# A change to a kernel

A Trainium2 kernel in raw Bass. Each change is traced through the code before it is run; then its result is given, and at the end why.

## The inputs

From the reference program:

~~~python
D_MODEL = 1024
BATCH = 1
SEQ = 256
DEPTH = 1
MIX_WIDTH = D_MODEL
DIFF_WIDTH = MIX_WIDTH // 2
RET_WIDTH = MIX_WIDTH - DIFF_WIDTH
N_DIFF_HEADS = 4
DIFF_V_DIM = DIFF_WIDTH // N_DIFF_HEADS
DIFF_QK_DIM = DIFF_V_DIM // 2
N_RET_HEADS = 4
RET_V_DIM = RET_WIDTH // N_RET_HEADS
RET_QK_DIM = RET_V_DIM // 2
DIFF_QK_COLS = N_DIFF_HEADS * 2 * DIFF_QK_DIM
RET_QK_COLS = N_RET_HEADS * RET_QK_DIM
SPLIT_SIZES = (DIFF_QK_COLS, DIFF_QK_COLS, DIFF_WIDTH, RET_QK_COLS, RET_QK_COLS, RET_WIDTH, RET_WIDTH)
SPLIT_POINTS = (512, 1024, 1536, 1792, 2048, 2560)
IN_COLS = 3072
ROPE_THETA = 500000.0
ROPE_FRACTION = 4
RET_THETA = 10000.0
Q_BLOCK = 128
RET_CHUNK = 128
N_KEYS = 128
N_EXPERTS = N_KEYS * N_KEYS
PEER_HEADS = 8
PEER_TOPK = 16
PEER_KEY_DIM = 256
PEER_TOKEN_BLOCK = 128
EPS = 1e-6
CHUNK = 64
N_MEM = 256
SSD_HEADS = 16
SSD_HEAD_DIM = 64
SSD_D_INNER = SSD_HEADS * SSD_HEAD_DIM
SSD_GROUPS = 4
SSD_STATE = 128
SSD_CONV = 4
MLA_HEADS = 16
MLA_Q_RANK = 384
def setup_inputs(seed=0):
    out = dict(first_inputs(seed))
    for name, value in second_inputs(seed + 1).items():
        if name != "x":
            out[name + "_2"] = value
    return out
def setup_inputs(seed=0):
    import zlib
    import numpy as np
    out = dict(_drawn_inputs(seed))
    spreads = {}
    factors = {'diff_lambda': 4.316,
     'ret_norm_g': 2.926,
     'norm_mix_w_2': 2.935,
     'ssd_conv_b_2': 6.301,
     'ssd_norm_w_2': 4.717,
     'mla_q_norm_w_2': 8.0,
     'mla_kv_norm_w_2': 8.0,
     'norm_memx_w_2': 8.0,
     'norm_mem_w_2': 8.0,
     'norm_ffn_w_2': 4.746,
     'ffn_conv_b_2': 22.305,
     'norm_final_w_2': 7.933,
     'ssd_d_2': 4.82}
    for name, (base, spread) in spreads.items():
        noise = np.random.default_rng([zlib.crc32(name.encode()), seed]).standard_normal(out[name].shape)
        drawn = base * np.exp(spread * noise) if base else spread * noise
        out[name] = __import__('jax').numpy.asarray(drawn.astype(out[name].dtype))
    for name, factor in factors.items():
        out[name] = (out[name] * factor).astype(out[name].dtype)
    return out
~~~

## The kernel

This version passes the check below. Parts that the changes do not touch are left out, as marked.

~~~python
from contextlib import ExitStack
import numpy as np
import concourse.bass as bass
from concourse import mybir
ALU = mybir.AluOpType
ACT = mybir.ActivationFunctionType
F32 = mybir.dt.float32
F32R = mybir.dt.float32r
I32 = mybir.dt.int32
U32 = mybir.dt.uint32
AX = mybir.AxisListType.X
P = 128
T, D = 256, 1024
TT = T // P
KD = D // P
EPS = 1e-6
HD = 4
# ... lines 18 to 26 left out
NS = 3
STAGES = [("w_in", 24), ("w_out", 8), ("queries", 20), ("mem_k", 8), ("mem_v", 8), ("experts", 2 * NK),
          ("z", 8), ("dt_q", 4), ("kv_rope", 4), ("xbc", 16), ("q_up", 5), ("kv_up", 4),
          ("w_out_2", 16), ("mem_q", 8), ("mem_o", 8), ("ffn", 3 * FF)]
SLOT, _n = {}, 0
for _name, _k in STAGES:
    SLOT[_name] = _n
# ... lines 34 to 41 left out
    if _j % 4 == 0 and _j or _j == 15:
        QUERY_ORDER.append(("key", (_j - 1) // 4, 4))
QUERY_AT = {(what, 4 * b + i if what == "query" else b): n for n, (what, b, i) in enumerate(QUERY_ORDER)}
PARTS = {5: 1, 6: 1, 7: 1, 8: 3, 9: 1, 10: 2, 11: 1, 12: 3, 13: 1, 14: 2}
XBC = [8, 12, 9, 13, 10, 14, 11, 15] + list(range(8))
def _steps():
    at, source = {}, []
    def stage(name, slots):
        at[name] = len(source)
        source.extend(slots)
    x = SLOT["experts"]
    down = [x + max(0, 2 * k - 1) for k in range(NK)]
    up = [x + min(2 * k + 2, 2 * NK - 1) for k in range(NK)]
    late = [down[EARLY]]
    for k in range(EARLY, NK):
        late += down[k + 1:k + 2] + [up[k]]
    order = ["w_in", "w_out", "mem_k", "queries", "mem_v", "experts", "dt_q", "kv_rope", "z", "q_up", "kv_up", "xbc",
             "w_out_2", "mem_q", "mem_o", "ffn"]
    for name in order:
        n = dict(STAGES)[name]
        if name == "experts":
            stage("early_down", down[:EARLY])
            stage("bridge", late[:1])
            stage("early_up", up[:EARLY])
            stage("late", late[1:])
        elif name == "mem_v":
# ... lines 68 to 76 stand in the diff
            stage(name, [SLOT[name] + (k + KD) % (2 * KD) for k in range(2 * KD)])
        elif name == "queries":
            x = SLOT[name]
            q = [x + QUERY_ORDER[i][1] * 5 + QUERY_ORDER[i][2] for i in range(20)]
            values = list(range(SLOT["mem_v"], SLOT["mem_v"] + 8))
            stage(name, q[:19])
            stage("mem_v_first", values[:2])
            stage("last_keys", q[19:])
            stage("mem_v", values[2:])
        else:
            stage(name, range(SLOT[name], SLOT[name] + n))
    return at, source
STEP, SOURCE = _steps()
DVE_FIRST, DVE_LAST = STEP["early_up"] + NS, STEP["late"] + NS
def early_group(k):
    return ((k - E_FIRST) * KD + KD - 1) // CHUNKS
def early_cut(k):
    return 0 if k < E_FIRST else min(early_group(k) + 3, GROUPS)
def early_ready(g):
    return sum(early_cut(k) <= g for k in range(EARLY))
TURNS = [("attn_norm", 8), ("qk", 6), ("mem_a", 2), ("mem_b", 2), ("mix_d", 2), ("mix_r", 2), ("ffn_norm", 4), ("chosen", 2), ("norm_mix", 8),
         ("latents", 3), ("mix_h", 4), ("ssd", 4),
         ("norm_memx", 8), ("norm_ffn", 8)]
COPIES = [("w_in", 7, 5), ("mem_k", 8, 0), ("mem_v", 4, 0), ("dt_q", 1, 1), ("kv_rope", 1, 1), ("z", 4, 0),
          ("q_up", 3, 3), ("kv_up", 4, 4), ("mem_q", 4, 4)]
def _bases():
# ... lines 103 to 107 left out
        if name in ("qk", "chosen"):
            at, av = at + (n + 1) // 2, av + n // 2
    copy, ca, cv = {}, 0, 0
    for name, a, v in COPIES:
        copy[name] = (ca, cv)
        ca, cv = ca + a, cv + v
    return turn, copy
TURN, COPY = _bases()
SPLIT, _n = {}, 0
for _name, _k in [("attn_norm", 8), ("mem_a", 4), ("mem_b", 4), ("mix_d", 4), ("mix_r", 4), ("ffn_norm", 8), ("w_query", 16), ("norm_mix", 8), ("latents", 5),
                  ("mix_h", 8), ("mla_out", 8), ("ssd", 8), ("norm_memx", 8), ("norm_ffn", 8)]:
    SPLIT[_name] = _n
    _n += _k
LOW, _n = {}, 0
for _name, _k in [("attn_norm", 8), ("mem_a", 4), ("mem_b", 4), ("mix_d", 4), ("mix_r", 4), ("ffn_norm", 8), ("norm_mix", 8), ("latents", 5), ("mix_h", 8),
                  ("mla_out", 8), ("ssd", 8), ("norm_memx", 8), ("norm_ffn", 8)]:
    LOW[_name] = _n
    _n += _k
UP = [("q_up", c, 3, k) for c in range(3) for k in range(3)] + [("kv_up", c, 2, k) for c in range(4) for k in range(2)]
CB_AT = {4: 0, 5: 1, 8: 2, 9: 3}
XS_AT = {12: (0, 0, 7), 13: (1, 0, 3)}
OUT_AT = {6: 0, 10: 1, 14: 2}
HALF_AT, AHEAD = (1, 2, 4, 5, 7, 8, 10, 12, 14), 3
HALVES = [(0, 0), (1, 0), (2, 0), (0, 1), (1, 1), (2, 1)] + [(k, t) for k in range(3, KD) for t in range(TT)]
USE = {"experts": 0, "w_out_2": 1, "mem_o": 2, "ffn": 3}
RAW_AT = [(4, 0), (5, 0), (6, 0), (7, 0), (0, 0), (1, 0), (2, 0), (3, 0)]
# ... lines 134 to 140 stand in the diff
def shape_constants():
    f = np.float32
    pos = np.arange(T, dtype=f)
    rot = 16
    inv = np.power(f(500000.0), -np.arange(rot // 2, dtype=f) * f(2.0) / f(rot)).astype(f)
    ret = (f(1.0) / np.power(f(10000.0), np.linspace(0.0, 1.0, 32, dtype=f))).astype(f)
    mla = (f(1.0) / np.power(f(10000.0), np.arange(0, 32, 2, dtype=f) / f(32))).astype(f)
    by_token = lambda a: a.reshape(TT, P, -1).transpose(1, 0, 2).reshape(P, -1)
    a1, a2 = pos[:, None] * inv[None], pos[:, None] * ret[None]
    i, j = np.arange(T)[None, :], np.arange(T)[:, None]
    parts = [
        ("ident", np.eye(P)),
        ("iota", np.broadcast_to(np.arange(P), (P, P))),
        ("cos_d", by_token(np.cos(a1))), ("sin_d", by_token(np.sin(a1))),
        ("cos_r", by_token(np.cos(a2))), ("sin_r", by_token(np.sin(a2))),
        ("inv_m", np.broadcast_to(mla, (P, 16))),
        ("later", by_token(np.maximum(i - j, 0))),
        ("earlier", by_token(np.maximum(j - i, 0))),
        ("tri", by_token((j <= i))),
        ("mask", by_token(np.where(i // 64 <= j // 64, 0.0, NEG))),
    ]
    at, n = {}, 0
    for name, a in parts:
        at[name] = (n, n + a.shape[1])
        n += a.shape[1]
    return np.concatenate([np.asarray(a, f) for _, a in parts], axis=1), at
# ... lines 167 to 181 left out
AREA = dict(
    x_scaled=(24576, 26624), squares=(26624, 27648),
    proj=(0, 6144), qk_t=(6144, 9216), decay=(9216, 11264), gate_r=(11264, 12288), e_diff=(12288, 13312),
    a_diff=(13312, 13824), at_diff=(13824, 14336), o_diff=(14336, 15360), p_ret=(15360, 17408),
# ... lines 186 to 198 left out
def two_blocks(nc, weights, consts, cols_in, rows_in, x_in, mem_in, pos_in, out):
    with ExitStack() as ctx:
# ... lines 201 to 222 left out
        sm = sb("sm", [P, 2, 16])
        rope = sb("rope", [P, 130])
        pos_i = sb("pos_i", [P, TT], I32)
        bank = ctx.enter_context(nc.psum_tensor("bank", [P, 8, 512], F32))
# ... lines 227 to 253 left out
        qk_t = area("qk_t", "p (b t) -> p b t", t=T)
        decay = area("decay", "p (h j i) -> p h j i", h=HD, j=TT)
        gate_r = area("gate_r", "p (t c) -> p t c", t=TT)
        e_diff = area("e_diff", "p (b k) -> p b k", k=T)
        a_diff = area("a_diff", "p (b k) -> p b k", b=2)
        at_diff = area("at_diff", "p (b k q) -> p b k q", b=2, k=2)
        o_diff = area("o_diff", "p (t c) -> p t c", t=TT)
        p_ret = area("p_ret", "p (h j i) -> p h j i", h=HD, j=TT)
# ... lines 262 to 291 left out
        s = {name: ctx.enter_context(nc.semaphore(name)) for name in (
# ... lines 293 to 298 left out
            "diff_scores", "diff_shift", "diff_exp", "diff_mixed", "diff_turned", "diff_t_copied", "diff_out", "diff_out_copied", "in_rotated", "gains_turned", "gains_copied", "head_summed", "head_gated", "head_squared", "head_factor", "ret_centered", "head_mixed",
            "ret_scores", "ret_decayed", "ret_out", "ret_out_copied",
# ... lines 301 to 375 left out
        def _(pe):
# ... lines 377 to 380 left out
            def both(pair, *index):
                return [x[index] for x in pair]
# ... lines 383 to 498 left out
                if half == 1:
                    mm.then_inc(s["spent"], 1)
            def diff_pair(p, to):
                pe.wait_ge(s["in_rotated"], (2, 2, 4, 4, 8, 8)[p])
                for b in (2 * p, 2 * p + 1):
                    for t in range(TT):
                        x = proj[:, t, b * P:(b + 1) * P] if b < 8 else proj[:, t, 1536 + (b - 8) * P:1536 + (b - 7) * P]
                        at = (b % 2) * T + t * P
                        mm = pe.transpose(bank[:, to, at:at + P], x, ident)
                mm.then_inc(s["turned"], 1)
            for i in range(8):
                in_unit(i)
            pe.wait_ge(s["rows_loaded"], 16)
            for i in range(5):
                g = row("diff_g") if i == 0 else row("ret_g")[:, (i - 1) * P:i * P]
                mm = pe.matmul(bank[:, 5, i:i + 1], g, ident[:, 0:1], start=True, stop=True)
            mm.then_inc(s["gains_turned"], 1)
            for i in range(8, 20):
                in_unit(i)
            pe.wait_ge(s["gains_copied"], 1)
            diff_pair(0, 4)
            diff_pair(1, 5)
            for i in range(20, 24):
                in_unit(i)
            pe.wait_ge(s["decay_arg"], HD)
            diff_pair(2, 6)
# ... lines 525 to 541 stand in the diff
                    pe.wait_ge(s["diff_out_copied"], u)
                for k in range(2):
                    mm = pe.transpose(bank[:, 6, k * P:(k + 1) * P], a_diff[:, u % 2, k * P:(k + 1) * P], ident)
                mm.then_inc(s["diff_turned"], 1)
            def diff_out(u):
                h, t = units[u]
                pe.wait_ge(s["diff_t_copied"], u + 1)
                for k in range(2):
                    mm = pe.matmul(bank[:, 6, T:T + P], at_diff[:, u % 2, k, :],
                                   proj[:, k, 1024 + h * P:1024 + (h + 1) * P], start=(k == 0), stop=(k == 1))
                mm.then_inc(s["diff_out"], 1)
# ... lines 553 to 564 stand in the diff
            def half_turn(name, source, bank0):
                for p in range(2):
                    for b in (2 * p, 2 * p + 1):
                        for t in range(TT):
# ... lines 569 to 582 stand in the diff
                    for j in range(TT):
                        mm = pe.matmul(bank[:, 6 + t, h * P:(h + 1) * P], p_ret[:, h, j, t * P:(t + 1) * P],
                                       proj[:, j, 2048 + h * P:2048 + (h + 1) * P], start=(j == 0), stop=(j == 1))
                mm.then_inc(s["ret_out"], 1)
            diff_pair(4, 4)
            diff_pair(5, 5)
            in_unit(42)
            pe.wait_ge(s["copied_act"], 5)
            pe.wait_ge(s["copied_dve"], 5)
            pe.wait_ge(s["norm_scaled"], SCALED["mem"])
            half_turn("mem_a", lambda b, t: mem[:, t, b * P:(b + 1) * P], 0)
            pe.wait_ge(s["turned_out_act"], TURN["qk"][1] + 3)
# ... lines 595 to 612 stand in the diff
                    for h in range(2):
                        mm = product(bank[:, 2 * t + h, :], both(h_t, every, k, slice(t * P, (t + 1) * P)),
                                     both(w_parts, every, n % NS, slice(h * 512, (h + 1) * 512)),
                                     start=(k == 0), stop=(k == KD - 1))
                        if k == KD - 1 and 2 * t + h < 3:
                            mm.then_inc(s["mixer_half"], 1)
                mm.then_inc(s["spent"], 1)
            def mem_key(j):
                n = KEY_SLOT[j]
                if j >= 2:
                    pe.wait_ge(s["copied_act"], COPY["mem_k"][0] + j - 1)
                wait_slot(pe, n)
                for k in range(KD):
                    mm = product(bank[:, 4 + j % 2, 0:T], both(w_parts, every, n % NS, slice(k * P, (k + 1) * P)),
                                 both(mem_t, every, k, slice(0, T)), start=(k == 0), stop=(k == KD - 1))
                mm.then_inc(s["spent"], 1)
            low("mem_b", 3)
            pe.wait_ge(s["head_mixed"], 1)
            half_turn("mix_d", lambda b, t: mix[:, t, b * P:(b + 1) * P], 0)
            mem_key(0)
            pe.wait_ge(s["copied_act"], 7)
# ... lines 634 to 645 stand in the diff
                    pe.wait_ge(s["norm_scaled"], SCALED["ffn"])
                    turn("ffn_norm", lambda b, t: x_scaled[:, t, b * P:(b + 1) * P], KD)
            def values(i):
                c, n = i // 4, VALUE_SLOT[i]
                if i % 4 == 0:
                    pe.wait_ge(s["keys_copied"], 6 + 2 * c)
                wait_slot(pe, n)
                for half in range(2):
                    k = 2 * (i % 4) + half
                    for t in range(TT):
                        mm = product(bank[:, 4 + 2 * c + t, :], both(mem_t, every, k, slice(t * P, (t + 1) * P)),
                                     both(w_parts, every, n % NS, slice(half * 512, (half + 1) * 512)),
                                     start=(k == 0), stop=(k == KD - 1))
                mm.then_inc(s["spent"], 1)
            for i, (what, b, at) in enumerate(QUERY_ORDER):
                n = QUERY_SLOT[i]
                if i == 19:
                    values(0)
                    values(1)
                if what == "query":
                    j = 4 * b + at
                    if j >= 3:
                        pe.wait_ge(s["split_dve"], j - 2)
                    wait_slot(pe, n)
                    for k in range(KD):
                        if j == 0:
# ... lines 672 to 675 left out
                else:
                    pe.wait_ge(s["split_dve"], 4 * b + 4)
                    if b == 0:
                        pe.wait_ge(s["copied_act"], COPY["mem_k"][0] + 8)
# ... lines 680 to 754 left out
            X = STEP["late"] - 1
# ... lines 756 to 797 left out
            def up(i):
# ... lines 799 to 806 left out
                elif i == 2:
# ... lines 808 to 836 left out
            def cb_product(g):
                if g == 0:
                    pe.wait_ge(s["cum_copied"], 1)
                elif g == 2:
# ... lines 841 to 885 left out
            def out_turn(pair, to):
                pe.wait_ge(s["mla_out_copied"], pair + 1)
                for b in (2 * pair, 2 * pair + 1):
# ... lines 889 to 1014 left out
            def mem_q(j):
# ... lines 1016 to 1018 left out
                elif j >= 4:
# ... lines 1020 to 1143 left out
        def _(act):
            done = [0]
            def link(ins):
                done[0] += 1
                ins.then_inc(s["act_done"], 1)
                act.wait_ge(s["act_done"], done[0])
# ... lines 1150 to 1154 left out
            def hi_parts(upto):
                for n in range(made[0], upto):
                    width = DTQ if 0 <= n - STEP["dt_q"] < 4 else KVR if 0 <= n - STEP["kv_rope"] < 4 else 512
                    if width < 512:
                        k = n % NS
                        act.wait_ge(loaded[k], 16 * (n // NR + 1))
                        act.wait_ge(s["spent"], n - (NS - 1))
                        nc.scalar.copy(used(w_hi[:, k, :], width), used(ring[:, k, :], width)).then_inc(s["hi_made"], 1)
                    elif n < NS:
                        act.wait_ge(loaded[n], 16)
                        nc.scalar.copy(w_hi[:, n, :], ring[:, n, :]).then_inc(s["hi_made"], 1)
                    else:
                        hi_part(n, n % NS, 16 * (n // NR + 1))
                made[0] = max(made[0], upto)
# ... lines 1169 to 1252 left out
            def decay_exp(h):
                act.wait_ge(s["decay_arg"], h + 1)
                nc.scalar.activation(decay[:, h, :, :], decay[:, h, :, :], ACT.Exp).then_inc(s["decay_exp"], 1)
            def in_copied(c):
                act.wait_ge(s["spent"], STEP["w_in"] + 4 * (c + 1))
                if c == 0:
                    act.wait_ge(s["norm_factor"], NORMS["attn"] + 1)
                nc.scalar.mul(proj[:, 0, c * 512:(c + 1) * 512], bank[:, 2 * (c % 2), :], rstd[:, 2:3]).then_inc(s["copied_act"], 1)
            def diff_evac(p, at):
                act.wait_ge(s["turned"], TURN["qk"][0] + p + 1)
                nc.scalar.copy(qk_t[:, 2 * p:2 * p + 2, :], bank[:, at, :].rearrange("p (b t) -> p b t", t=T)).then_inc(s["turned_out_act"], 1)
            hi_parts(4 + NS)
            in_copied(0)
            decay_exp(0)
            hi_parts(6 + NS)
            decay_exp(1)
            hi_parts(8 + NS)
            in_copied(1)
            decay_exp(2)
            hi_parts(10 + NS)
            diff_evac(0, 4)
            hi_parts(11 + NS)
            decay_exp(3)
            hi_parts(12 + NS)
            in_copied(2)
            diff_evac(2, 6)
            def diff_exp(u):
                act.wait_ge(s["diff_shift"], u + 1)
                for m in range(2):
                    b = bank[:, 4 + u % 2, m * T:(m + 1) * T]
                    ins = nc.scalar.activation(b, b, ACT.Exp, bias=sm[:, u % 2, m:m + 1], scale=0.125,
                                               accum_out=sm[:, u % 2, 2 + m:3 + m])
                ins.then_inc(s["diff_exp"], 1)
            diff_exp(0)
            for u in range(8):
                if u + 1 < 8:
                    diff_exp(u + 1)
                hi_parts(13 + u + NS)
                act.wait_ge(s["diff_turned"], u + 1)
                if u >= 2:
                    act.wait_ge(s["diff_out"], u - 1)
                nc.scalar.copy(at_diff[:, u % 2, :, :], bank[:, 6, 0:T].rearrange("p (k q) -> p k q", k=2))\
                    .then_inc(s["diff_t_copied"], 1)
                if u in (2, 6):
                    in_copied(3 + u // 4)
            diff_evac(4, 4)
            stat = area("stat")
            hi_parts(21 + NS)
            act.wait_ge(s["diff_out_copied"], 8)
            def diff_squares(t):
                for h in range(HD):
                    ins = nc.scalar.activation(mix[:, t, h * P:(h + 1) * P], o_diff[:, t, h * P:(h + 1) * P], ACT.Square,
                                               accum_out=stat[:, 4 * t + h:4 * t + h + 1])
                return ins
            diff_squares(0)
            turned_hi("mem_a", mem_t, 4, lambda b: col("mem_g", b), bank0=0)
            diff_squares(1).then_inc(s["head_squared"], 1)
            hi_parts(22 + NS)
            act.wait_ge(s["head_mean"], 1)
            nc.scalar.activation(stat[:, 16:24], stat[:, 8:16], ACT.Sqrt).then_inc(s["head_root"], 1)
            hi_parts(23 + NS)
            turned_hi("mem_b", mem_t, 4, lambda b: col("mem_g", 4 + b), bank0=0, first=4)
            act.wait_ge(s["head_factor"], 1)
            for t in range(TT):
                for h in range(HD):
                    ins = nc.scalar.mul(mix[:, t, h * P:(h + 1) * P], o_diff[:, t, h * P:(h + 1) * P], stat[:, 24 + 4 * t + h:25 + 4 * t + h])
            ins.then_inc(s["head_mixed"], 1)
            act.wait_ge(s["spent"], STEP["w_in"] + 24)
            for t in range(TT):
                nc.scalar.activation(gate_r[:, t, :], bank[:, 2 + t, :], ACT.Silu, scale=rstd[:, 2 + t:3 + t]).then_inc(s["copied_act"], 1)
            turned_hi("mix_d", h_t, 4, lambda b: stat[:, 96:97], bank0=0)
            hi_parts(25 + NS)
            act.wait_ge(s["ret_centered"], 1)
            for h in range(HD):
                ins = nc.scalar.activation(area("squares")[:, h * P:(h + 1) * P], o_ret[:, 0, h * P:(h + 1) * P], ACT.Square,
                                           accum_out=stat[:, 32 + h:33 + h])
            ins.then_inc(s["head_squared"], 1)
            def mem_k_copied(j):
                act.wait_ge(s["spent"], KEY_SLOT[j] + 1)
                nc.scalar.copy(mk_first[:, j, :], bank[:, 4 + j % 2, 0:T]).then_inc(s["copied_act"], 1)
            mem_k_copied(0)
            hi_parts(26 + NS)
            act.wait_ge(s["head_mean"], 2)
            nc.scalar.activation(stat[:, 48:56], stat[:, 40:48], ACT.Sqrt).then_inc(s["head_root"], 1)
            hi_parts(27 + NS)
            act.wait_ge(s["head_factor"], 2)
            for h in range(HD):
# ... lines 1340 to 1360 stand in the diff
            hi_parts(KEY_SLOT[6] + 1 + NS)
            mem_k_copied(6)
            turned_hi("ffn_norm", h_t, 4, lambda b: col("ffn_g", 4 + b), first=4, skip=4)
            hi_parts(KEY_SLOT[7] + 1 + NS)
            mem_k_copied(7)
            for i, (what, b, at) in enumerate(QUERY_ORDER):
                n = QUERY_SLOT[i]
                hi_parts(n + 1 + NS)
                act.wait_ge(s["spent"], n + 1)
                if what == "query":
                    nc.scalar.copy(pq_t[0][:, 4 * b + at, :], bank[:, (4 * b + at) % 3, 0:T]).then_inc(s["split_act"], 1)
                else:
                    for t in range(TT):
                        nc.scalar.copy(keys[:, t, b, :], bank[:, 4 + 2 * (b % 2) + t, :]).then_inc(s["keys_copied"], 1)
            for c in range(2):
                n = VALUE_SLOT[4 * c + 3] + 1
                hi_parts(n + NS)
                act.wait_ge(s["spent"], n)
                for t in range(TT):
                    nc.scalar.copy(mv_first[:, t, c * 512:(c + 1) * 512], bank[:, 4 + 2 * c + t, :])\
                        .then_inc(s["copied_act"], 1)
            act.wait_ge(s["copied_act"], COPY["mem_v"][0] + 4)
            act.dma_start(mem_kv[:, 0, :], area("mk_first")).then_inc(s["mem_kv_stored"], 16)
            act.dma_start(mem_kv[:, 1, :], area("mv_first")).then_inc(s["mem_kv_stored"], 16)
            def gelu_early(k):
                hi_parts(STEP["early_down"] + k + 1 + NS)
# ... lines 1387 to 1429 left out
            X = STEP["late"] - 1
# ... lines 1431 to 1550 left out
            def out_hi(pair, at):
                act.wait_ge(s["o_turned"], pair + 1)
                for b in (2 * pair, 2 * pair + 1):
# ... lines 1554 to 1630 left out
            def mem_exp(u):
                act.wait_ge(s["mem_shift"], u + 1)
                b = bank[:, 4 + u % 2, 0:T]
                nc.scalar.activation(b, b, ACT.Exp, bias=sm[:, u % 2, 0:1], scale=late[:, 2 + u % 2:3 + u % 2],
                                     accum_out=sm[:, u % 2, 1:2]).then_inc(s["mem_exp"], 1)
# ... lines 1636 to 1723 left out
        def _(dve):
            v = nc.vector
            done = [0]
            def link(ins):
                done[0] += 1
                ins.then_inc(s["dve_done"], 1)
                dve.wait_ge(s["dve_done"], done[0])
# ... lines 1731 to 1805 left out
            def rotate(x1, x2, cos, sin, tmp):
                v.tensor_tensor(tmp(0), x1, cos, ALU.mult)
                v.tensor_tensor(tmp(1), x2, sin, ALU.mult)
                v.tensor_tensor(tmp(2), x2, cos, ALU.mult)
                link(v.tensor_tensor(tmp(3), x1, sin, ALU.mult))
                v.tensor_tensor(x1, tmp(0), tmp(1), ALU.subtract)
                link(v.tensor_tensor(x2, tmp(2), tmp(3), ALU.add))
# ... lines 1813 to 1831 left out
            v.tensor_reduce(lam[:, 0:2], lt, AX, ALU.add).then_inc(s["lambda_products"], 1)
# ... lines 1833 to 1865 left out
                dve.wait_ge(s["spent"], STEP["w_in"] + 4 * (c + 1))
                if c == 0:
                    dve.wait_ge(s["norm_factor"], NORMS["attn"] + 1)
                v.tensor_scalar(proj[:, 1, c * 512:(c + 1) * 512], bank[:, 2 * (c % 2) + 1, :], rstd[:, 3:4], None, ALU.mult).then_inc(s["copied_dve"], 1)
            def both_copied(c):
                dve.wait_ge(s["copied_dve"], c + 1)
                dve.wait_ge(s["copied_act"], c + 1)
            def diff_evac(p, at):
                dve.wait_ge(s["turned"], TURN["qk"][0] + p + 1)
                v.tensor_copy(qk_t[:, 2 * p:2 * p + 2, :], bank[:, at, :].rearrange("p (b t) -> p b t", t=T)).then_inc(s["turned_out_dve"], 1)
            decay_arg(0)
            in_copied(0)
            both_copied(0)
            for t in range(TT):
                rotated(0, t, 0, 8, 8, "cos_d", "sin_d")
            decay_arg(1)
            decay_arg(2)
            dve.wait_ge(s["gains_turned"], 1)
            v.tensor_copy(stat[:, 96:101], bank[:, 5, 0:5]).then_inc(s["gains_copied"], 1)
            in_copied(1)
            both_copied(1)
            for t in range(TT):
                rotated(1, t, 0, 8, 8, "cos_d", "sin_d")
            decay_arg(3)
            diff_evac(1, 5)
            in_copied(2)
            diff_evac(3, 4)
            def diff_shift(u):
                dve.wait_ge(s["diff_scores"], 2 * u + 2)
                link(v.tensor_reduce(sm[:, u % 2, 4:6], bank[:, 4 + u % 2, :].rearrange("p (m k) -> p m k", m=2), AX, ALU.max))
                v.tensor_scalar(sm[:, u % 2, 0:2], sm[:, u % 2, 4:6], -0.125, None, ALU.mult).then_inc(s["diff_shift"], 1)
            def diff_mixed(u):
                dve.wait_ge(s["diff_exp"], u + 1)
                if u >= 2:
                    dve.wait_ge(s["diff_turned"], u - 1)
                b, tmp = bank[:, 4 + u % 2, :], e_diff[:, u % 2, :]
                link(v.reciprocal(sm[:, u % 2, 6:8], sm[:, u % 2, 2:4]))
                link(v.tensor_scalar(sm[:, u % 2, 8:9], sm[:, u % 2, 7:8], lam[:, 5:6], None, ALU.mult))
                link(v.tensor_scalar(tmp, b[:, T:2 * T], sm[:, u % 2, 8:9], None, ALU.mult))
                v.scalar_tensor_tensor(out=a_diff[:, u % 2, :], in0=b[:, 0:T], scalar=sm[:, u % 2, 6:7],
                                       in1=tmp, op0=ALU.mult, op1=ALU.add).then_inc(s["diff_mixed"], 1)
            def out_copied(u):
                h, t = u // 2, u % 2
                dve.wait_ge(s["diff_out"], u + 1)
                v.tensor_copy(o_diff[:, t, h * P:(h + 1) * P], bank[:, 6, T:T + P]).then_inc(s["diff_out_copied"], 1)
            diff_shift(0)
            diff_mixed(0)
            for u in range(8):
                if u:
                    out_copied(u - 1)
                if u + 1 < 8:
                    diff_shift(u + 1)
                if u in (3, 7):
                    in_copied(3 + u // 4)
                if u == 3:
                    both_copied(3)
                if u in (3, 4, 5, 6):
                    rotated(3, (u - 3) // 2, 4 * ((u - 3) % 2), 4 * ((u - 3) % 2) + 4, 32, "cos_r", "sin_r")
                if u + 1 < 8:
                    diff_mixed(u + 1)
            out_copied(7)
            diff_evac(5, 5)
            def ret_decayed(h):
                dve.wait_ge(s["ret_scores"], h + 1)
                dve.wait_ge(s["decay_exp"], h + 1)
                v.scalar_tensor_tensor(out=p_ret[:, h, :, :].rearrange("p j i -> p (j i)"), in0=bank[:, 4 + h % 2, :],
                                       scalar=0.125, in1=decay[:, h, :, :].rearrange("p j i -> p (j i)"),
                                       op0=ALU.mult, op1=ALU.mult).then_inc(s["ret_decayed"], 1)
# ... lines 1934 to 1946 left out
            ret_decayed(0)
            ret_decayed(1)
            turned_lo("mem_a", mem_t, 4, lambda b: col("mem_g", b), bank0=0)
            head_mean(0)
            ret_decayed(2)
            ret_decayed(3)
            head_factor(0)
            turned_lo("mem_b", mem_t, 4, lambda b: col("mem_g", 4 + b), bank0=0, first=4)
            dve.wait_ge(s["ret_out"], HD)
            heads = lambda a: a.rearrange("p (h c) -> p h c", c=P)
            for t in range(TT):
                v.tensor_reduce(stat[:, 64 + 4 * t:68 + 4 * t], heads(bank[:, 6 + t, :]), AX, ALU.add)
# ... lines 1959 to 1962 left out
            for t in range(TT):
                v.tensor_tensor(heads(o_ret[:, t, :]), heads(bank[:, 6 + t, :]),
                                stat[:, 72 + 4 * t:76 + 4 * t].unsqueeze(2).broadcast_to([P, HD, P]), ALU.subtract).then_inc(s["ret_centered"], 1)
# ... lines 1966 to 1968 left out
            link(v.tensor_reduce(stat[:, 36:40], heads(sq), AX, ALU.add))
# ... lines 1970 to 1975 left out
            head_factor(1)
            x = heads(mix[:, 1, 512:1024])
            v.tensor_tensor(x, x, stat[:, 60:64].unsqueeze(2).broadcast_to([P, HD, P]), ALU.mult).then_inc(s["head_mixed"], 1)
            turned_lo("mix_r", h_t, 4, lambda b: stat[:, 97 + b:98 + b], bank0=6, first=4)
            def trig_arg():
                BIG = 12582912.0
                ang, turns = rope[:, 2:34], rope[:, 34:66]
                dve.wait_ge(s["pos_loaded"], 16)
                link(v.tensor_copy(rope[:, 0:2], pos_i[:, :]))
                for t in range(TT):
                    link(v.tensor_scalar(ang[:, t * 16:t * 16 + 16], const("inv_m"), rope[:, t:t + 1], None, ALU.mult))
                for i, shift in enumerate((0.0, 0.25)):
                    r_ = rope[:, 66 + 32 * i:98 + 32 * i]
                    link(v.tensor_scalar(turns, ang, 0.15915494309189535, shift, ALU.mult, ALU.add))
                    link(v.tensor_scalar(turns, turns, BIG, None, ALU.add))
                    link(v.tensor_scalar(turns, turns, BIG, None, ALU.subtract))
                    link(v.scalar_tensor_tensor(out=r_, in0=turns, scalar=-6.28125, in1=ang, op0=ALU.mult, op1=ALU.add))
                    link(v.scalar_tensor_tensor(out=r_, in0=turns, scalar=-0.0019340515136718750, in1=r_, op0=ALU.mult, op1=ALU.add))
                    link(v.scalar_tensor_tensor(out=r_, in0=turns, scalar=-1.2556659146e-06, in1=r_, op0=ALU.mult, op1=ALU.add))
                    if i:
                        link(v.tensor_scalar(r_, r_, 1.5707963267948966, None, ALU.add))
                    link(v.tensor_scalar(r_, r_, 3.1415925, -3.1415925, ALU.min, ALU.max))
                signal("trig_arg")
            for t in range(TT):
                for h in range(2):
# ... lines 2001 to 2007 stand in the diff
            norm(NORMS["ffn"], xres)
            turned_lo("ffn_norm", h_t, KD, lambda b: col("ffn_g", b))
            dve.wait_ge(s["gain_row_loaded"], 16)
            v.tensor_tensor(mix_gain[:, :], mix_gain[:, :], col("mix_g", 0, 8), ALU.mult).then_inc(s["mix_gain"], 1)
            vals = area("vals", "p (g c) -> p g c", c=TOPK)
            idx = area("idx", "p (g c) -> p g c", c=TOPK).bitcast(U32)
            spare = area("spare")
            sets = keys.rearrange("p t b (i c) -> p (t b i) c", c=NK)
            cand = area("cand", "p (g c) -> p g c", c=256)
            pairs = vals.rearrange("p (g s) c -> p g s c", s=2)
            best = area("best", "p (g c) -> p g c", c=TOPK)
            pos = area("pos", "p (g c) -> p g c", c=TOPK).bitcast(U32)
            def top16(values, top, index, rest):
                link(v.max(top[:, 0:8], values))
                v.max_index(index[:, 0:8], top[:, 0:8], values)
                link(v.match_replace(rest, top[:, 0:8], values, -3.0e38))
                link(v.max(top[:, 8:16], rest))
                v.max_index(index[:, 8:16], top[:, 8:16], rest)
            def choose(part):
                u, i = part // 3, part % 3
                b, t, h = u // 4, u % 4 // 2, u // 4 * 2 + u % 2
                g = t * PH + h
                if i < 2:
                    dve.wait_ge(s["keys_copied"], 2 * b + t + 1)
                    top16(sets[:, 2 * g + i, :], vals[:, 2 * g + i, :], idx[:, 2 * g + i, :], spare[:, i * NK:(i + 1) * NK])
# ... lines 2033 to 2083 left out
            for t in range(TT):
                for f, ch in enumerate(("hi", "lo")):
# ... lines 2086 to 2089 left out
                    link(v.tensor_reduce(chosen[:, 2 * f + t, :], eq, AX, ALU.add))
            for t in range(TT):
                bt = best[:, 8 * t:8 * t + 8, :]
                dve.wait_ge(s["gate_exp"], t + 1)
                link(v.tensor_reduce(gst[:, 16 + t * 8:24 + t * 8], bt, AX, ALU.add))
# ... lines 2095 to 2150 left out
            X = STEP["late"] - 1
# ... lines 2152 to 2237 left out
            def mix_lo(pair):
                dve.wait_ge(s["split_act"], SPLIT["mix_h"] + 2 * pair + 2)
                for b in (2 * pair, 2 * pair + 1):
                    v.scalar_tensor_tensor(out=h_t[1][:, b, :], in0=bank[:, pair, (b % 2) * T:(b % 2 + 1) * T], scalar=col("mix_g", b),
# ... lines 2242 to 2244 left out
            tmp = lambda i: squares[:, i * 256:(i + 1) * 256].rearrange("p (h c) -> p h c", c=16)
            def rope_products(t):
# ... lines 2247 to 2250 left out
                v.tensor_tensor(tmp(0), x1, w16(cos(t)), ALU.mult)
                v.tensor_tensor(tmp(1), x2, w16(sin(t)), ALU.mult)
                v.tensor_tensor(tmp(2), x2, w16(cos(t)), ALU.mult)
                link(v.tensor_tensor(tmp(3), x1, w16(sin(t)), ALU.mult))
            def rope_sums(t):
                v.tensor_tensor(qh(t)[:, :, 64:80], tmp(0), tmp(1), ALU.subtract)
                link(v.tensor_tensor(qh(t)[:, :, 80:96], tmp(2), tmp(3), ALU.add))
# ... lines 2258 to 2275 left out
            def masked(h):
# ... lines 2277 to 2283 left out
                for t in range(TT):
                    ins = v.tensor_reduce(m_max[:, 2 * (h % 2) + t:2 * (h % 2) + t + 1],
                                          b[:, t * P:t * P + (t + 1) * P], AX, ALU.max, negate=True)
# ... lines 2287 to 2317 left out
            def out_lo(pair, at):
                dve.wait_ge(s["split_act"], SPLIT["mla_out"] + 2 * pair + 2)
                for b in (2 * pair, 2 * pair + 1):
# ... lines 2321 to 2414 left out
            def mem_shift(u):
                dve.wait_ge(s["mem_scores"], u + 1)
                link(v.tensor_reduce(sm[:, u % 2, 3:4], bank[:, 4 + u % 2, 0:T], AX, ALU.max))
                v.tensor_scalar(sm[:, u % 2, 0:1], sm[:, u % 2, 3:4], late[:, 4 + u % 2:5 + u % 2], None, ALU.mult).then_inc(s["mem_shift"], 1)
            def mem_scaled(u):
# ... lines 2420 to 2422 left out
                link(v.reciprocal(sm[:, u % 2, 2:3], sm[:, u % 2, 1:2]))
                v.tensor_scalar(e_x[:, u % 2, :], bank[:, 4 + u % 2, 0:T], sm[:, u % 2, 2:3], None, ALU.mult).then_inc(s["mem_scaled"], 1)
# ... lines 2425 to 2510 left out
def lay_out(i):
# ... lines 2512 to 2539 left out
    order = [panels(a["w_in"][0]), deep(a["w_out"][0]), queries,
# ... lines 2541 to 2579 left out
~~~

## The check

Each version is built for the chip and then run in the instruction-level simulator with its race detector on. The run must end, and the outputs must be finite and agree with the reference within bounds. A version can fail by a data race, a semaphore race, a deadlock, NaN or inf, wrong values, a read of memory that it has not written, or a refusal by the build. The simulator fills memory that was never written with NaN and refuses most reads of bytes that still belong to an earlier tile. The race detector takes semaphore waits and drains, with what follows from them, as order. Queue order serves between TensorE's matmuls and transposes, except in the row-tile case below; on another engine it does not order a compute instruction's write after an earlier compute instruction's read, whatever the distance. It also counts as data races, when nothing orders them, two engines on one PSUM bank and 32-partition quadrant, reads included; two matmuls from different row tiles of one tiling mode into one bank and quadrant; and two Pool instructions in which different Q7 cores both read or both write the same 16 partitions, the cores being counted from each operand's start partition. A wait on an engine's compute instruction covers its earlier compute instructions. Most reads of SBUF or PSUM bytes last written under another tensor's name are refused, padding included.

## Change 1, to the kernel above

~~~diff
--- before.py
+++ after.py
@@ -68,9 +68,11 @@
             continue
         elif name == "w_out":
             stage("mem_k_first", [SLOT["mem_k"]])
-            stage(name, range(SLOT[name], SLOT[name] + n))
+            stage("w_out", range(SLOT[name], SLOT[name] + 4))
+            stage("mem_k_second", [SLOT["mem_k"] + 1, SLOT["mem_k"] + 2])
+            stage("w_out_late", range(SLOT[name] + 4, SLOT[name] + n))
         elif name == "mem_k":
-            stage(name, range(SLOT[name] + 1, SLOT[name] + n))
+            stage(name, range(SLOT[name] + 3, SLOT[name] + n))
         elif name == "xbc":
             stage(name, [SLOT[name] + j for j in XBC])
         elif name == "w_out_2":
@@ -134,7 +136,8 @@
 FIRST_AT = [(4, 0), (5, 0), (6, 0), (7, 0), (2, 0), (2, T), (3, 0), (3, T)]
 SCALED = {"mem": 2, "ffn": 4, "mix": 6}
 QUERY_SLOT = [STEP["queries"] + i for i in range(19)] + [STEP["last_keys"]]
-KEY_SLOT = [STEP["mem_k_first"]] + [STEP["mem_k"] + i for i in range(7)]
+KEY_SLOT = [STEP["mem_k_first"]] + [STEP["mem_k_second"] + i for i in range(2)] + [STEP["mem_k"] + i for i in range(5)]
+OUT_SLOT = [STEP["w_out"] + i for i in range(4)] + [STEP["w_out_late"] + i for i in range(4)]
 VALUE_SLOT = [STEP["mem_v_first"] + i for i in range(2)] + [STEP["mem_v"] + i for i in range(6)]
 MEMX_AT = [(0, 0), (1, 0), (4, 0), (5, 0), (6, 0), (7, 0), (2, 0), (3, 0)]
 NORMS = {"attn": 0, "mem": 1, "ffn": 2, "final1": 3, "mix": 4, "memx": 5, "ffn2": 6, "final2": 7}
@@ -525,17 +528,15 @@
             pe.wait_ge(s["turned_out_act"], TURN["qk"][1] + 1)
             diff_pair(3, 4)
             units = [(h, t) for h in range(HD) for t in range(TT)]
-            def diff_scores(u):
+            def diff_scores(u, m):
                 h, t = units[u]
-                if u >= 2:
+                r = slice(m * 64, m * 64 + 64)
+                if m == 1:
+                    pe.wait_ge(s["diff_scores"], 2 * u + 1)
+                elif u >= 2:
                     pe.wait_ge(s["diff_mixed"], u - 1)
-                for m in range(2):
-                    r = slice(m * 64, m * 64 + 64)
-                    mm = pe.matmul(bank[:, 4 + u % 2, m * T:(m + 1) * T], qk_t[r, h, t * P:(t + 1) * P],
-                                   qk_t[r, 4 + h, :], start=True, stop=True)
-                    mm.then_inc(s["diff_scores"], 1)
-                    if m == 0:
-                        pe.wait_ge(s["diff_scores"], 2 * u + 1)
+                pe.matmul(bank[:, 4 + u % 2, m * T:(m + 1) * T], qk_t[r, h, t * P:(t + 1) * P],
+                          qk_t[r, 4 + h, :], start=True, stop=True).then_inc(s["diff_scores"], 1)
             def diff_turn(u):
                 pe.wait_ge(s["diff_mixed"], u + 1)
                 if u:
@@ -553,12 +554,15 @@
             in_unit(24)
             pe.wait_ge(s["turned_out_act"], TURN["qk"][1] + 2)
             pe.wait_ge(s["turned_out_dve"], TURN["qk"][2] + 2)
-            diff_scores(0)
+            diff_scores(0, 0)
             in_unit(25)
+            diff_scores(0, 1)
             for u in range(len(units)):
                 if u + 1 < len(units):
-                    diff_scores(u + 1)
+                    diff_scores(u + 1, 0)
                 in_unit(26 + 2 * u)
+                if u + 1 < len(units):
+                    diff_scores(u + 1, 1)
                 diff_turn(u)
                 in_unit(27 + 2 * u)
                 diff_out(u)
@@ -569,14 +573,16 @@
                             at = (b % 2) * T + t * P
                             mm = pe.transpose(bank[:, bank0 + p, at:at + P], source(b, t), ident)
                     mm.then_inc(s["turned"], 1)
-            def ret_scores(h):
-                r = slice((h % 2) * 64, (h % 2) * 64 + 64)
-                if h >= 2:
-                    pe.wait_ge(s["ret_decayed"], h - 1)
+            def ret_scores(pair):
+                if pair:
+                    pe.wait_ge(s["ret_decayed"], 2 * pair)
                 for j in range(TT):
-                    mm = pe.matmul(bank[:, 4 + h % 2, j * T:(j + 1) * T], qk_t[r, 10 + h // 2, j * P:(j + 1) * P],
-                                   qk_t[r, 8 + h // 2, :], start=True, stop=True)
-                mm.then_inc(s["ret_scores"], 1)
+                    for e in range(2):
+                        r = slice(e * 64, e * 64 + 64)
+                        mm = pe.matmul(bank[:, 4 + e, j * T:(j + 1) * T], qk_t[r, 10 + pair, j * P:(j + 1) * P],
+                                       qk_t[r, 8 + pair, :], start=True, stop=True)
+                        if j == 1:
+                            mm.then_inc(s["ret_scores"], 1)
             def ret_out(h):
                 pe.wait_ge(s["ret_decayed"], h + 1)
                 for t in range(TT):
@@ -595,18 +601,16 @@
             pe.wait_ge(s["turned_out_dve"], TURN["qk"][2] + 3)
             ret_scores(0)
             in_unit(43)
-            ret_scores(1)
             pe.wait_ge(s["diff_out_copied"], 8)
             for h in range(HD):
                 in_unit(44 + h)
                 ret_out(h)
-                if h + 2 < HD:
-                    ret_scores(h + 2)
                 if h == 1:
+                    ret_scores(1)
                     low("mem_a", 3)
                     half_turn("mem_b", lambda b, t: mem[:, t, 512 + b * P:512 + (b + 1) * P], 0)
             def out_slot(k, ready):
-                n = STEP["w_out"] + k
+                n = OUT_SLOT[k]
                 wait_slot(pe, n)
                 low(ready, k % 4)
                 for t in range(TT):
@@ -634,12 +638,14 @@
             low("mix_d", 3)
             for k in range(4):
                 out_slot(k, "mix_d")
+            mem_key(1)
             pe.wait_ge(s["head_mixed"], 3)
             half_turn("mix_r", lambda b, t: mix[:, t, 512 + b * P:512 + (b + 1) * P], 6)
+            mem_key(2)
             for k in range(4, KD):
                 out_slot(k, "mix_r")
             low("mix_r", 3)
-            for j in range(1, 8):
+            for j in range(3, 8):
                 mem_key(j)
                 if j == 5:
                     pe.wait_ge(s["mixer_added"], 2 * TT)
@@ -1340,21 +1346,25 @@
                 x = mix[:, 0, 512 + h * P:512 + (h + 1) * P]
                 ins = nc.scalar.mul(x, x, stat[:, 56 + h:57 + h])
             ins.then_inc(s["head_mixed"], 1)
-            hi_parts(28 + NS)
+            hi_parts(KEY_SLOT[1] + NS)
+            mem_k_copied(1)
             turned_hi("mix_r", h_t, 4, lambda b: stat[:, 97 + b:98 + b], bank0=6, first=4)
+            hi_parts(KEY_SLOT[2] + NS)
             nc.scalar.activation(warm_1[:, :], ident[:, 0:1], ACT.Sqrt)
-            hi_parts(STEP["w_out"] + KD - 1 + NS)
+            hi_parts(OUT_SLOT[4] + NS)
+            mem_k_copied(2)
+            hi_parts(OUT_SLOT[7] + NS)
             for t in range(TT):
                 act.wait_ge(s["mixer_added"], 2 * t + 2)
                 nc.scalar.activation(squares, xres[:, t, :], ACT.Square, accum_out=ssq[:, t:t + 1]).then_inc(s["norm_summed"], 1)
                 act.wait_ge(s["norm_summed"], 2 * NORMS["ffn"] + t + 1)
-                hi_parts(KEY_SLOT[1] + NS + t)
+                hi_parts(KEY_SLOT[3] + NS + t)
             act.wait_ge(s["norm_mean"], NORMS["ffn"] + 1)
             nc.scalar.activation(rstd[:, 0:2], ssq[:, 2:4], ACT.Sqrt).then_inc(s["norm_rooted"], 1)
-            mem_k_copied(1)
+            mem_k_copied(3)
             act.wait_ge(s["norm_factor"], NORMS["ffn"] + 1)
             nc.scalar.mul(x_scaled[:, 0, :], xres[:, 0, :], rstd[:, 2:3]).then_inc(s["norm_scaled"], 1)
-            for j in range(2, 6):
+            for j in range(4, 6):
                 hi_parts(KEY_SLOT[j] + 1 + NS)
                 mem_k_copied(j)
             turned_hi("ffn_norm", h_t, 4, lambda b: col("ffn_g", b))
@@ -2001,7 +2011,7 @@
                     if 2 * t + h < 3:
                         dve.wait_ge(s["mixer_half"], 2 * t + h + 1)
                     else:
-                        dve.wait_ge(s["spent"], STEP["w_out"] + KD)
+                        dve.wait_ge(s["spent"], OUT_SLOT[7] + 1)
                     v.tensor_tensor(xres[:, t, h * 512:(h + 1) * 512], xres[:, t, h * 512:(h + 1) * 512],
                                     bank[:, 2 * t + h, :], ALU.add).then_inc(s["mixer_added"], 1)
             dve.wait_ge(s["mixer_added"], 2 * TT)
~~~

### Trace

1. The hunks in order.
 - `_steps`: stage order becomes `mem_k_first`, four `w_out`, `mem_k_second` (two), `w_out_late` (four), five `mem_k`.
 - `KEY_SLOT` is rebuilt, `OUT_SLOT` is new.
 - `diff_scores(u, m)`: one half per call, banks 4 and 5, semaphores `diff_scores` and `diff_mixed`.
 - Its calls are now split around `in_unit`.
 - `ret_scores(pair)`: two heads, banks 4 and 5, semaphores `ret_scores` and `ret_decayed`; its calls move.
 - `out_slot` takes `OUT_SLOT[k]`.
 - `mem_key(1)` and `mem_key(2)` move ahead of the last four `out_slot` calls.
 - ACT: `hi_parts` bounds change, and `mem_k_copied(1)` and `(2)` move earlier.
 - DVE: the last mixer wait becomes `OUT_SLOT[7] + 1`.

2. Slot numbers. `w_in` is 0..23, `mem_k_first` 24, `w_out` 25..28, `mem_k_second` 29 and 30, `w_out_late` 31..34, `mem_k` 35..39, and `queries` starts at 40. The sources are `mem_k` +0, then +1 and +2, then +3..+7, so each panel appears once and the total of 16 is unchanged. `KEY_SLOT` = 24, 29, 30, 35..39 and `OUT_SLOT` = 25..28, 31..34.
 PE consumes `mem_key(0)` 24, `out_slot` 0..3 at 25..28, `mem_key(1)` 29, `mem_key(2)` 30, `out_slot` 4..7 at 31..34, `mem_key(3..7)` 35..39. This is ascending, so `spent` still counts slots. Any other use of `STEP["w_out"]` or `STEP["mem_k"]` lies in left-out lines.

3. `diff_scores`: do the two halves, which are different row tiles in one bank, stay ordered? Half 0 uses partitions 0..63 and half 1 uses 64..127, both into bank `4 + u % 2`. Half 1 begins with `pe.wait_ge(s["diff_scores"], 2 * u + 1)`. The issue order is (0,0), (0,1), (1,0), (1,1), giving increments 1, 2, 3, 4. For u=0 the wait is for 1, for u=1 for 3, and for u=7 for 15, each reached by the matching half 0. Half 0 for u≥2 waits `diff_mixed >= u-1`, so DVE has finished with the bank. DVE's `2 * u + 2` still means both halves. Row tiles are therefore separated by a semaphore, which the Trainium skill's PSUM page asks for between row tiles in one bank.

4. Does splitting around `in_unit` form a cycle? Half (u+1, 1) now follows `in_unit(26+2u)`, slot 13+u. ACT's `diff_exp(u+1)` waits for that half, so the hi part of slot 13+u must be made earlier. Before the loop, `hi_parts(12 + NS)` makes slots up to 14; trip u-1 makes up to 14+u. For u=0 slot 13 is ready; for u=3 slot 16 is made by trip 2 (up to 17); for u=6 slot 19 by trip 5 (up to 20). Bank reuse in `in_unit(32)` (column block 4, banks 0 and 1) depends on block 2, copied before ACT's and DVE's loops. `in_unit(40)`, at u=7, has no score half behind it. The `in_unit` evacuations use banks 0..3, away from 4 and 5. No cycle appears.

5. `ret_scores(pair)`. Order: j=0 e=0 bank 4, j=0 e=1 bank 5, j=1 e=0 bank 4 (+1), j=1 e=1 bank 5 (+1). Could two row tiles meet in one bank? e=0 always goes to bank 4 with partitions 0..63 and e=1 to bank 5 with 64..127, so each bank sees a single row tile. Head h = 2·pair+e gives bank `4 + h % 2`, `qk_t[10 + h // 2]` and `qk_t[8 + h // 2]`, matching DVE's `ret_decayed(h)`. The count reaches h+1 with both j halves of that head written, since matmuls complete in program order by the tensor-engine page of the Trainium skill. Every group is one matmul with start set, so clearing the bank's bits destroys no open sum.
 Before pair 0 the third evacuations of `diff_pair(4,4)` and `(5,5)` are awaited on ACT and DVE, so both banks are free. Pair 1 waits `ret_decayed >= 2`, covering the reads of both banks.

6. Does moving pair 1 after `ret_out(1)` stall? `ret_out(1)` waits `ret_decayed >= 2`, and DVE issues `ret_decayed(0)` and `(1)` consecutively, needing only counts 1 and 2 from pair 0. DVE then does `turned_lo("mem_a")`, which rests on ACT and an earlier `half_turn`. `ret_decayed(2)` needs 3, given by pair 1, which PE issues before `low("mem_a", 3)`. `in_unit(45)`, slot 22, has its hi part from `hi_parts(13 + u + NS)` at u=7 (slots up to 22). PE proceeds to `ret_out(2)` and `(3)`, satisfied by counts 3 and 4.

7. `mem_key(1)` and `(2)`. Bank 5 for j=1 was last read by `ret_decayed(3)`, awaited by `ret_out(3)`. For j=2, bank 4, the wait is `copied_act >= 7 + 1`, the increment of `mem_k_copied(0)`. j=3 waits 9, which is copy 1; j=4 waits 10, copy 2. `mem_t` is complete because `low("mem_b", 3)` precedes `mem_key(0)`. `half_turn("mix_r")` uses banks 6 and 7, `out_slot` 0..3, so nothing collides with 4 and 5.

8. ACT's hi parts against PE; making slot n needs `spent >= n - 2`.
 - `hi_parts(29+3)`: up to 31, needs spent 29, after `out_slot(3)`; the hi parts of 25..28 exist by `hi_parts(26 + NS)`, and 29 by `27 + NS`.
 - `mem_k_copied(1)` waits spent 30, after `mem_key(1)`, which PE issues before its `head_mixed >= 3` wait; ACT's own share of `head_mixed` precedes it.
 - `turned_hi("mix_r")` follows PE's turn.
 - `hi_parts(33)` needs 30, already met.
 - `hi_parts(34)` needs 31, after `mem_key(2)`, whose slot 30 is made.
 - `mem_k_copied(2)` waits 31.
 - `hi_parts(37)` ends at 36, needs 34, after `out_slot(6)`; slots 31..33 are made, and the successive waits advance with them.
 - t=0: `hi_parts(38)` needs 35, after `out_slot(7)`; t=1: `hi_parts(39)` needs 36, after `mem_key(3)`, whose copy count 9 stands.
 - `mem_k_copied(3)` waits 36. For j=4, slots up to 39 need 37, after `mem_key(4)`, count 10 present. For j=5, need 38, after `mem_key(5)`, count 11 present.
 Copies run 0..7 in order with none missing or doubled.

9. DVE's mixer: the first three sums wait `mixer_half`, the last `spent >= 35`, which is slot 34 finished, the final `out_slot`. Later `mem_key` calls write banks 4 and 5 while DVE reads 0..3.

10. Earlier writes of `mk_first[:, 1:3, :]`: might the bytes still serve another area? Copy 1 can now run while DVE still finishes the token-1 retention heads. The `mk_first` entry of `AREA` is left out, so an overlap with a live area cannot be shown. Row 0 of the same area is written earlier still, by an unmoved line, without a printed conflict.

11. Weighing: every new wait has its increment, row tiles stay apart or ordered, and slots are consumed in staging order. The riskiest access is half 1 in the same bank as half 0 after an intervening `in_unit`; `pe.wait_ge(s["diff_scores"], 2 * u + 1)` closes it. The remaining doubt is the unprinted `mk_first` placement and unprinted users of `STEP`. The forecast is a pass.

Verdict before the run: it passes the check (chance of passing: 83 in 100).

### Result

The version passed the check.

## Why change 1 passed

A near version failed with a data race:

~~~text
PsumBankConflict: PSUM bank conflict (core 0): DVE READ(bank) and the earlier PE WRITE(bank) both use PSUM bank 4, partitions 0-31, and nothing orders them: the earlier instruction is PE instruction #196 and engine DVE is only synchronized with PE instructions through #189.
Prior Instruction I-1325 :  PE Matmult out=[dt.float32@bank_set+2304:[[4096, 128], [1, 256]]] in=[dt.float32@arena_set+7168:[[32768, 64], [1, 256]], dt.float32@arena_set+6272:[[32768, 64], [1, 128]]] start_tensor_calc=True stop_tensor_calc=True tile_size=(64, 128) tile_position=(0, 0)  update:S[diff_scores]++1
[cut]
~~~

From that version to this one:

~~~diff
--- before.py
+++ after.py
@@ -529,12 +529,13 @@
             diff_pair(3, 4)
             units = [(h, t) for h in range(HD) for t in range(TT)]
-            def diff_scores(u):
+            def diff_scores(u, m):
                 h, t = units[u]
-                if u >= 2:
+                r = slice(m * 64, m * 64 + 64)
+                if m == 1:
+                    pe.wait_ge(s["diff_scores"], 2 * u + 1)
+                elif u >= 2:
                     pe.wait_ge(s["diff_mixed"], u - 1)
-                for m in range(2):
-                    r = slice(m * 64, m * 64 + 64)
-                    pe.matmul(bank[:, 4 + m, u % 2 * T:(u % 2 + 1) * T], qk_t[r, h, t * P:(t + 1) * P],
-                              qk_t[r, 4 + h, :], start=True, stop=True).then_inc(s["diff_scores"], 1)
+                pe.matmul(bank[:, 4 + u % 2, m * T:(m + 1) * T], qk_t[r, h, t * P:(t + 1) * P],
+                          qk_t[r, 4 + h, :], start=True, stop=True).then_inc(s["diff_scores"], 1)
             def diff_turn(u):
                 pe.wait_ge(s["diff_mixed"], u + 1)
@@ -554,10 +555,13 @@
             pe.wait_ge(s["turned_out_act"], TURN["qk"][1] + 2)
             pe.wait_ge(s["turned_out_dve"], TURN["qk"][2] + 2)
-            diff_scores(0)
+            diff_scores(0, 0)
             in_unit(25)
+            diff_scores(0, 1)
             for u in range(len(units)):
                 if u + 1 < len(units):
-                    diff_scores(u + 1)
+                    diff_scores(u + 1, 0)
                 in_unit(26 + 2 * u)
+                if u + 1 < len(units):
+                    diff_scores(u + 1, 1)
                 diff_turn(u)
                 in_unit(27 + 2 * u)
@@ -1282,5 +1286,5 @@
                 act.wait_ge(s["diff_shift"], u + 1)
                 for m in range(2):
-                    b = bank[:, 4 + m, u % 2 * T:(u % 2 + 1) * T]
+                    b = bank[:, 4 + u % 2, m * T:(m + 1) * T]
                     ins = nc.scalar.activation(b, b, ACT.Exp, bias=sm[:, u % 2, m:m + 1], scale=0.125,
                                                accum_out=sm[:, u % 2, 2 + m:3 + m])
@@ -1899,5 +1903,5 @@
             def diff_shift(u):
                 dve.wait_ge(s["diff_scores"], 2 * u + 2)
-                link(v.tensor_reduce(sm[:, u % 2, 4:6], bank[:, 4:6, u % 2 * T:(u % 2 + 1) * T], AX, ALU.max))
+                link(v.tensor_reduce(sm[:, u % 2, 4:6], bank[:, 4 + u % 2, :].rearrange("p (m k) -> p m k", m=2), AX, ALU.max))
                 v.tensor_scalar(sm[:, u % 2, 0:2], sm[:, u % 2, 4:6], -0.125, None, ALU.mult).then_inc(s["diff_shift"], 1)
             def diff_mixed(u):
@@ -1905,9 +1909,9 @@
                 if u >= 2:
                     dve.wait_ge(s["diff_turned"], u - 1)
-                b, tmp = bank[:, 4:6, u % 2 * T:(u % 2 + 1) * T], e_diff[:, u % 2, :]
+                b, tmp = bank[:, 4 + u % 2, :], e_diff[:, u % 2, :]
                 link(v.reciprocal(sm[:, u % 2, 6:8], sm[:, u % 2, 2:4]))
                 link(v.tensor_scalar(sm[:, u % 2, 8:9], sm[:, u % 2, 7:8], lam[:, 5:6], None, ALU.mult))
-                link(v.tensor_scalar(tmp, b[:, 1, :], sm[:, u % 2, 8:9], None, ALU.mult))
-                v.scalar_tensor_tensor(out=a_diff[:, u % 2, :], in0=b[:, 0, :], scalar=sm[:, u % 2, 6:7],
+                link(v.tensor_scalar(tmp, b[:, T:2 * T], sm[:, u % 2, 8:9], None, ALU.mult))
+                v.scalar_tensor_tensor(out=a_diff[:, u % 2, :], in0=b[:, 0:T], scalar=sm[:, u % 2, 6:7],
                                        in1=tmp, op0=ALU.mult, op1=ALU.add).then_inc(s["diff_mixed"], 1)
             def out_copied(u):
~~~

The tightest place is banks 4 and 5 while difference-attention units overlap. Unit u+1's score matmuls are issued while DVE may still read unit u. In this version each unit keeps one bank, `bank[:, 4 + u % 2, m * T:(m + 1) * T]`, so units u and u+1 sit in different banks. Bank reuse at u+2 is held by `pe.wait_ge(s["diff_mixed"], u - 1)`. The price is that both halves, row tiles 0..63 and 64..127, share a bank; `pe.wait_ge(s["diff_scores"], 2 * u + 1)` in front of half 1 separates them.

The near version split by half instead: `bank[:, 4 + m, u % 2 * T:(u % 2 + 1) * T]`. Each row tile then had its own bank, but every unit used both banks and only the columns alternated. Its `diff_mixed >= u - 1` wait frees unit u-2's columns, not the bank. The message shows a PE matmul at `bank_set+2304` (bank 4, column 256, an odd unit), updating `diff_scores`, against a DVE read of bank 4 that had synchronised with PE only through #189, not #196. Likely the reader is an even unit's `diff_shift` or `diff_mixed`; the message does not name it.

The rule is on the PSUM skill page: two engines on one bank and quadrant conflict even at disjoint columns. The message agrees in naming a shared bank and partitions 0-31; it does not give the reader's columns.

On a chip. No chip run of this version is shown, and a pass in the simulator leaves that open.

The trace in hindsight. The forecast was right. Step 3 decided it: it closes both the row-tile order inside a bank and the bank's reuse after DVE. It never says that alternating banks by unit is what lets unit u+1's matmul run beside DVE's reads of unit u, which is the point the near version broke.

Step 4's "trip 2 (up to 17)" is right: `hi_parts(13 + u + NS)` at u=2 is `hi_parts(18)`. Step 8's counts hold against `KEY_SLOT` and `OUT_SLOT`.

Step 5's "third evacuations" matches the printed waits. 

Step 8 leaned on `hi_part`, whose definition is left out, and step 10 on the left-out `mk_first` area; the pass settles both doubts for this simulator, and the unprinted users of `STEP` in step 2.

To carry over. When score matmuls for the next unit overlap another engine's reads of the current one, check that they differ by PSUM bank, not merely by columns; where two row tiles then share a bank, check for a semaphore wait between them.
